# A change to a kernel

A Trainium2 kernel in raw Bass. Each change is traced through the code before it is run; then its result is given, and at the end why.

## The inputs

From the reference program:

~~~python
D_MODEL = 1024
BATCH = 1
SEQ = 512
DEPTH = 2
PLE_DIM = 256
MLA_HEADS = 8
MLA_NOPE = 64
MLA_ROPE = 32
MLA_V = 64
MLA_QK = MLA_NOPE + MLA_ROPE
MLA_Q_LORA = 384
MLA_KV_LORA = 128
ROPE_THETA = 10000.0
Q_BLOCK = 128
FNET_GROUPS = 4
GQA_Q_HEADS = 8
GQA_KV_HEADS = 2
GQA_GROUP = GQA_Q_HEADS // GQA_KV_HEADS
GQA_HEAD_DIM = 64
WINDOW = 128
WIN_BLOCK = 128
FFN_DIM = -(-8 * D_MODEL // (3 * 256)) * 256
RMS_EPS = 1e-6
IN_SPLITS = (MLA_Q_LORA, MLA_KV_LORA, MLA_ROPE,
             GQA_Q_HEADS * GQA_HEAD_DIM, GQA_KV_HEADS * GQA_HEAD_DIM, GQA_KV_HEADS * GQA_HEAD_DIM,
             D_MODEL, D_MODEL, D_MODEL)
IN_COLS = sum(IN_SPLITS)
DEPTH_2 = 1
CHUNK = 64
N_MEM = 256
BRANCH_WIDTH = 512
N_BRANCH = 3
LRU_WIDTH = BRANCH_WIDTH
LRU_BLOCKS = 8
LRU_BLOCK = LRU_WIDTH // LRU_BLOCKS
CONV_WIDTH = 4
LRU_C = 8.0
POOL_WIDTH = BRANCH_WIDTH
POOL_WINDOWS = (2, 4, 8, 16)
POOL_GROUPS = len(POOL_WINDOWS)
POOL_GROUP = POOL_WIDTH // POOL_GROUPS
ATT_HEADS = 8
def setup_inputs(seed=0):
    out = dict(first_inputs(seed))
    for name, value in second_inputs(seed + 1).items():
        if name != "x":
            out[name + "_2"] = value
    return out
def setup_inputs(seed=0):
    import zlib
    import numpy as np
    out = dict(_drawn_inputs(seed))
    spreads = {}
    factors = {'mla_q_norm': 3.863,
     'gqa_sink': 5.128,
     'g_mix_pre_2': 5.053,
     'lru_b_a_2': 8.0,
     'lru_b_x_2': 8.0,
     'pool_scale_2': 8.0,
     'b_gate_2': 8.0,
     'g_mix_post_2': 7.368,
     'g_mem_pre_2': 8.0,
     'g_mem_kv_2': 5.414,
     'g_mem_post_2': 28.584,
     'g_ffn_pre_2': 21.753,
     'g_ffn_post_2': 37.976}
    for name, (base, spread) in spreads.items():
        noise = np.random.default_rng([zlib.crc32(name.encode()), seed]).standard_normal(out[name].shape)
        drawn = base * np.exp(spread * noise) if base else spread * noise
        out[name] = __import__('jax').numpy.asarray(drawn.astype(out[name].dtype))
    for name, factor in factors.items():
        out[name] = (out[name] * factor).astype(out[name].dtype)
    return out
~~~

## The kernel

This version passes the check below. Parts that the changes do not touch are left out, as marked.

~~~python
from contextlib import ExitStack
import numpy as np
import concourse.bass as bass
from concourse import mybir
F32 = mybir.dt.float32
F32R = mybir.dt.float32r
I32 = mybir.dt.int32
ALU = mybir.AluOpType
ACT = mybir.ActivationFunctionType
AX_X = mybir.AxisListType.X
P = 128
S = 512
D = 1024
DEPTH = 2
KD = D // P
ST = S // P
# ... lines 17 to 19 left out
MLA_QK = NOPE + ROPE
Q_LORA, KV_LORA = 384, 128
GROUPS = 4
GW = D // GROUPS
GH = GW // 2
# ... lines 25 to 35 left out
TOPK = 128
BLK = 16
UC = BLK * P
# ... lines 39 to 49 left out
        at = m * (first + second)
# ... lines 51 to 59 left out
TILES = {
    "z1a": plain_tiles(8, 4),
# ... lines 62 to 65 left out
    "am": pair_tiles(8, 4, KD),
    "cm": pair_tiles(8, 4, KD),
    "bm2": pair_tiles(8, 4, KD),
    "wout": plain_tiles(8, KD),
    "gu": pair_tiles(8, 8, KF),
    "dn": down_tiles(),
    "pp": plain_tiles(2, KD),
    "ple": plain_tiles(8, KD),
    "z2": plain_tiles(8, 23),
# ... lines 75 to 80 left out
def end_units(tiles):
    return [max(t) // BLK for t in tiles]
# ... lines 83 to 86 left out
def cols(half):
    return slice(half * HALF, half * HALF + HALF)
# ... lines 89 to 118 left out
def stage(name, A=0, **more):
    c = dict(more)
    if name in TILES or name in ("four1", "four2"):
        rel = releases(name)
        c["U"] = len(rel)
        c["PU"] = sum(kind == "PU" for kind, _ in rel)
        c["T"] = {"four1": 16, "four2": 5, "z1b": 4, "uq": 16 + NO_TILES}.get(name) or len(TILES[name])
    c["A"] = A
    return name, c
STAGES1 = [
    stage("norm1", R=8, SS=4, N=2), stage("z1a", SQ=4, SS=4),
    stage("four1", A=16), stage("four2", A=5), stage("qn", N=2, R=4), stage("bm", A=8),
    stage("z1", A=1), stage("uq", A=16),
    stage("z1b", A=1), stage("mla", I=32, H=16, O=4), stage("gqa", I=32, H=16, O=4),
    stage("am", A=8), stage("cm", A=8, R=8),
    stage("wout", A=8, SS=6, AD=7), stage("post1", N=2, X=16),
# ... lines 135 to 141 stand in the diff
    stage("z2", A=9, R=8), stage("lru", A=12, R=4),
    stage("bm2", A=8), stage("am", A=8), stage("normm", R=8, SQ=8, SS=8, N=1),
    stage("mk"), stage("mv"), stage("dsa", I=32, H=16, O=4), stage("cm", A=8, R=8),
    stage("wout", A=8, SS=6, AD=7), stage("post1", N=2, X=16),
    stage("normh", W=16, SQ=16, Q=2, SS=4, N=2), stage("mq"), stage("mem", I=16, H=4, O=4),
    stage("mo", A=8, SS=6, AD=7), stage("postm", N=2, X=16),
# ... lines 148 to 152 left out
    at, out = dict.fromkeys(KINDS, 0), {}
# ... lines 154 to 158 left out
BASE1, TOTAL1 = bases(STAGES1)
BASE2, TOTAL2 = bases(STAGES2)
# ... lines 161 to 181 left out
class Counts:
    def __init__(self, base, layer):
        self.base, self.layer = base, layer
    def at(self, kind, stage_name, n):
        return self.layer * TOTAL1[kind] + (self.base[stage_name][kind] + n + AHEAD.get(kind, 0))
    def begun(self, kind, n):
        return self.layer * TOTAL1[kind] + n
    def raw(self, u):
        return (self.layer * (TOTAL1["U"] // 2) + (u // 2 + 1)) * 16
def block_kernel(nc, stream, xT, pT, memT, vec1, gains, cst, pos, out):
    with ExitStack() as ctx:
        def sem(name):
            return ctx.enter_context(nc.semaphore(name))
# ... lines 195 to 203 left out
        res = sb("res", 96, [4, S])
        sg = sb("sg", 104, [2, S])
        sq = sb("sq", 108, [2, S])
# ... lines 207 to 235 left out
        sq_x = ar("sq_x", 48, [KD, S])
# ... lines 237 to 331 left out
        bank = [ctx.enter_context(nc.psum_tensor(f"bank{i}", [P, S], F32)) for i in range(8)]
# ... lines 333 to 335 left out
        HALF_SS, HALF_RSTD = bank[6:8], bank[4:6]
# ... lines 337 to 349 left out
        tile_free = sem("tile_free")
        x_loaded = [sem(f"x_loaded{i}") for i in range(8)]
        gain_loaded = sem("gain_loaded")
        post_ready = sem("post_ready")
        x_ready = sem("x_ready")
        x_summed = sem("x_summed")
# ... lines 356 to 361 stand in the diff
        res_split = sem("res_split")
        sq_ready = sem("sq_ready")
        sq_added = sem("sq_added")
        ss_done = sem("ss_done")
# ... lines 366 to 397 left out
        idx_relu = sem("idx_relu")
        idx_added = sem("idx_added")
        out_done = sem("out_done")
# ... lines 401 to 406 stand in the diff
            return range(max(b - 1, 0), min(b + 2, ST))
        def items_of(a):
            if a["per_tile"] == 2:
# ... lines 410 to 451 left out
        def _(sp):
            sp.dma_start(raw[0][:, :], stream[0]).then_inc(raw_ready[0], 16)
            for half in range(2):
                for i in range(4):
                    k = slice(2 * i, 2 * i + 2)
                    sp.dma_start(x[:, k, cols(half)], xT.rearrange("(k p) s -> p k s", p=P)[:, k, cols(half)]).then_inc(x_loaded[4 * half + i], 16)
# ... lines 458 to 466 left out
        def _(pe):
# ... lines 468 to 482 left out
            def run(c, st, operand, first=0, last=None, width=S, after=None, together=None):
# ... lines 484 to 490 left out
                if together is not None:
                    seen, first = tiles[together][0] // BLK, together + 2
                    pe.wait_ge(lo_ready, c.at("U", st, seen + 1))
                    two = [free_bank(c, st, together + n)[:, 0:width] for n in range(2)]
# ... lines 495 to 539 left out
            def down(c, a_need):
                st = "dn"
                u0 = c.base[st]["U"]
                for u in range(12):
                    pair, part = u // 3, u % 3
# ... lines 545 to 559 left out
            def square_sum(ready, value, src, start, stop, ps=None):
                pe.wait_ge(ready, value)
                ps = SS_BANK if ps is None else ps
                nc.tensor.matmul(ps[:, 0:src.shape[-1]], ones, src, start=start, stop=stop).then_inc(ss_done, 1)
            def tree_sum(c, st, half):
                for j in range(2):
                    square_sum(sq_tree, c.at("Q", st, half + 1), sq8[:, j, cols(half)], j == 0, j == 1, ps=HALF_SS[half])
            def half_sum(c, st, half):
# ... lines 568 to 574 stand in the diff
            def begin(c, st, ending=None):
                u0 = c.base[st]["U"]
                for half in range(2):
                    at = cols(half)
                    for turn, p in enumerate(in_turn(half)):
                        if half == 0:
                            pe.wait_ge(lo_ready, c.at("U", st, p + 1))
                        ps = free_bank(c, st, 2 * half + turn)
                        hi, lo = home(c, u0 + p)
                        for k in range(KD):
                            if turn == 0:
                                pe.wait_ge(raw_split, c.begun("W", KD * half + k + 1))
                            for g in range(2):
# ... lines 588 to 600 stand in the diff
                items = items_of(a)
                for sem_, value in ready:
                    pe.wait_ge(sem_, value)
                def scores(t):
# ... lines 605 to 669 left out
            def merge(c, which, st, need=None, after=None):
                run(c, st, merge_operand(which, st, need), after=after)
# ... lines 672 to 690 left out
            def first_units(c, st, norm_st, before):
                u0 = c.base[st]["U"]
                for half in range(2):
                    at = cols(half)
                    for p in range(2):
# ... lines 696 to 699 left out
                        for k in range(KD):
                            if p == 0:
                                pe.wait_ge(raw_split, c.at("W", norm_st, KD * half + k + 1))
# ... lines 703 to 724 left out
            def first_block(L):
# ... lines 726 to 811 left out
                am = merge_operand(1, "am", lambda k: (o_split, c.at("O", "mla", k + 1)))
# ... lines 813 to 819 left out
                run(c, "ple", lambda n, j: (h_hi[:, j, :], h_lo[:, j, :], (raw_split, c.at("W", "xple", j + 1)) if n == 0 else None),
                    last=4, together=0)
# ... lines 822 to 826 left out
            def after_z2(n):
                if n == 10:
                    pe.wait_ge(act_took, c.at("A", "z2", 5))
# ... lines 830 to 832 left out
                for t in idx_items(n):
                    if t == 0:
                        pe.wait_ge(tile_free, c.at("T", "z2", 9))
# ... lines 836 to 843 left out
            def lru_operand(n, j):
                if n < 4:
                    return pool_hi[:, n, :], pool_lo[:, n, :], (res_split, c.at("R", "z2", 4 + n + 1))
                return ua_hi[:, n % 4, :], ua_lo[:, n % 4, :], (res_split, c.at("R", "z2", n % 4 + 1)) if n < 8 else None
# ... lines 848 to 854 stand in the diff
                return mem_hi[:, j, :], mem_lo[:, j, :], (res_split, c.at("R", "normm", j + 1)) if n == 0 else None
            def mem_kv(t):
                run_blocks(c, "mk", mem_operand, beside("mk", t, 2), N_MEM)
                if 16 <= t < 32:
# ... lines 859 to 883 left out
            for name, cnt in stages:
                table[name] = n
                n += 0 if name == "gu" else cnt.get("R", 0)
            table["all"] = n
# ... lines 888 to 894 stand in the diff
                ends = [0] * 16
            elif st == "four2":
                ends = [0] + [1] * GROUPS
            elif st == "dn":
# ... lines 899 to 908 left out
        def _(act):
# ... lines 910 to 914 left out
            def split_unit(c, st, u, extra=None):
                v = c.base[st]["U"] + u + 2
                if c.base is BASE2 and v >= TOTAL2["U"]:
                    return
                if not is_early(c, v) and not (st in ("z1a", "z2") and u == 0):
                    kind, n = releases(st)[u]
                    act.wait_ge(tile_done if kind == "T" else part_done, c.at(kind, st, n))
                if c.base is BASE1 and 0 <= v - c.base["bm"]["U"] < KD:
                    act.wait_ge(halves_ready, c.layer * KD + (v - c.base["bm"]["U"] + 1))
                else:
                    act.wait_ge(raw_ready[v % 2], c.raw(v))
                if st == "four1":
                    nc.scalar.activation(w_hi[v % 2][:, 0:UC // 2], raw[v % 2][:, 0:UC // 2], ACT.Copy)
                    nc.scalar.activation(wm_hi[:, :], raw[v % 2][:, UC // 2:UC], ACT.Copy).then_inc(hi_ready, 1)
                else:
                    nc.scalar.activation(home(c, v)[0][:, :], raw[v % 2][:, :], ACT.Copy).then_inc(hi_ready, 1)
            def stage_loop(c, st, evac, first=0):
                unit_steps(st, evac, lambda u: split_unit(c, st, u), first)
            def take_hi(c, st, n, a, dst, func=ACT.Copy, src=None, **kw):
# ... lines 934 to 936 left out
                nc.scalar.activation(dst, ps[:, :] if src is None else ps, func, **kw).then_inc(act_took, 1)
            def take_whole(c, st, n, dst, width):
                act.wait_ge(tile_done, c.at("T", st, n + 1))
                nc.scalar.activation(dst, bank[(c.base[st]["T"] + n) % 4][:, 0:width], ACT.Copy).then_inc(tile_free, 1)
            def square_slot(c, st, j):
                if j >= 2:
                    if "AD" in dict(STAGES1 + STAGES2)[st]:
                        act.wait_ge(sq_added, c.at("AD", st, max(j - 2, 1)))
# ... lines 945 to 949 left out
            def squares(c, st, j, src, ready, width=S):
                act.wait_ge(ready[0], ready[1])
                nc.scalar.activation(square_slot(c, st, j)[:, 0:width], src, ACT.Square).then_inc(sq_ready, 1)
# ... lines 953 to 963 left out
            def split_hi(c, st, r, dst, src, ready):
                act.wait_ge(ready[0], ready[1])
                nc.scalar.activation(dst, src, ACT.Copy).then_inc(res_hi, 1)
            def begin_hi(m, half, ready):
                act.wait_ge(ready[0], ready[1])
# ... lines 969 to 975 stand in the diff
            def begun_root(c, half):
                act.wait_ge(ss_done, c.at("SS", "norm1", 2 * half + 2))
                r = rstd[:, 0, cols(half)]
                link(nc.scalar.activation(r, HALF_SS[half][:, 0:HALF], ACT.Ln, bias=EPS, scale=1.0 / D))
# ... lines 980 to 990 stand in the diff
                link(nc.scalar.activation(r, HALF_SS[half][:, 0:HALF], ACT.Ln, bias=EPS, scale=1.0 / D))
                nc.scalar.activation(dst, r, ACT.Exp, scale=-0.5).then_inc(rms_ready, 1)
            def half_squares(c, st, n):
                half, two = (n - 4) // 2, n % 2
                act.wait_ge(sq_added, c.at("AD", st, 3 + two * (2 + 2 * half)))
                act.wait_ge(tile_done, c.at("T", st, n + 1))
                nc.scalar.activation(sq[:, :, cols(half)], bank[(c.base[st]["T"] + n) % 4][:, :].rearrange("p (i s) -> p i s", i=2),
                                     ACT.Square).then_inc(act_took, 1)
            def raw_half(c, st, which, after, half, m):
# ... lines 1000 to 1003 left out
                nc.scalar.activation(sq8[:, m, at], x[:, m, at], ACT.Square).then_inc(sq_ready, 1)
# ... lines 1005 to 1031 left out
            def merge(c, which, st, b_gate=None, extra=None):
                def evac(n):
                    m = n // 2
                    if n % 2 == 0:
                        act.wait_ge(tile_free, c.at("T", st, n - 2))
                        kw = {} if b_gate is None else {"bias": cc("b_gate", 8 * b_gate + m)}
                        take_hi(c, st, n, m, sg[:, m % 2, :], ACT.Sigmoid, **kw)
                    elif st == "bm":
                        if m >= 2:
                            act.wait_ge(tile_free, c.at("T", st, n - 1))
                        act.wait_ge(tile_done, c.at("T", st, n + 1))
                        ps = bank[(c.base[st]["T"] + n) % 4]
                        nc.scalar.activation(sq[:, m % 2, 1:EVEN - 1], ps[:, EVEN:S], ACT.Copy).then_inc(odd_taken, 1)
                    elif st == "cm":
                        r = c.base[st]["R"] + m
                        split_hi(c, st, m, MERGED[which][1][:, m, :], res[:, r % 4, :], (res_ready, result_value(c, st, m)))
                    if n % 2 == 1 and extra is not None:
                        extra(m)
                stage_loop(c, st, evac)
# ... lines 1051 to 1104 left out
            def gate_up(c):
# ... lines 1106 to 1111 left out
                for p in range(2):
                    act.wait_ge(gated, c.at("G", st, p + 1))
                    nc.scalar.activation(a_hi[:, p, :], res[:, p, :], ACT.Copy).then_inc(res_hi, 1)
                with act.Fori(1, KF // 2) as i:
                    for p in range(2):
# ... lines 1117 to 1119 left out
                        nc.scalar.activation(a_hi[:, bass.ds(i * 2 + p, 1), :].rearrange("p a s -> p (a s)"), res[:, p, :], ACT.Copy).then_inc(res_hi, 1)
# ... lines 1121 to 1135 left out
            for half in range(2):
                for m in range(KD):
                    begin_hi(m, half, (x_loaded[4 * half + m // 2], 16))
                    if half == 1 and m % 2 == 1:
                        begin_squares(m // 2, half)
                if half == 0:
                    act.wait_ge(raw_ready[1], 16)
                    nc.scalar.activation(w_hi[1][:, :], raw[1][:, :], ACT.Copy).then_inc(hi_ready, 1)
# ... lines 1144 to 1149 stand in the diff
                act.dma_start(vec[:, :], vec1[bass.ds(L, 1)].rearrange("a p n -> (a p) n")).then_inc(vec_loaded, 16)
                act.dma_start(p_f[:, :, :], pT[bass.ds(L, 1)].rearrange("a (k p) s -> p (a k) s", p=P)).then_inc(p_loaded, 16)
                norm_begun(c, "z1a", 4)
                def evac_four1(n):
# ... lines 1154 to 1162 left out
                    squares(c, "z1a", j, cq[:, j, :], (tile_free, c.at("T", "z1a", 4 - j // 2)))
# ... lines 1164 to 1214 left out
                def gate_am(n):
                    if n % 2 == 0:
                        act.wait_ge(tile_free, c.at("T", "am", n - 2))
# ... lines 1218 to 1222 left out
                act.wait_ge(p_loaded, L * 16 + 16)
# ... lines 1224 to 1231 left out
                def ple_gate(n):
                    act.wait_ge(tile_free, c.at("T", "ple", n - 1))
                    take_hi(c, "ple", n, n, sg[:, n % 2, :] if n < 4 else res[:, n - 4, :], ACT.Sigmoid)
                def ple_squares(n):
                    if n < 4:
                        squares(c, "ple", n, e[:, n, :], (tile_free, c.at("T", "ple", n + 1)))
# ... lines 1238 to 1246 stand in the diff
                    if n % 2 == 1:
                        split_unit(c, "ple", n // 2)
                ple_gate(4)
                split_unit(c, "ple", 2)
                ple_squares(4)
                ple_gate(5)
                log_table()
                ple_squares(5)
                half_root(c, "ple", 0, 3, HALF_RSTD[0][:, 0:HALF])
# ... lines 1256 to 1271 stand in the diff
                        begin_squares(m // 2, 1)
                assert chain["n"] <= CHAIN_PER_LAYER
                act.sem_inc(achain, CHAIN_PER_LAYER - chain["n"])
            for L in range(DEPTH):
                first_block(L)
# ... lines 1277 to 1284 left out
            def evac_z2(n):
# ... lines 1286 to 1298 left out
                for t in idx_items(n):
# ... lines 1300 to 1303 left out
                    nc.scalar.activation(sq[:, t % 2, 0:w], SCORES[t % 2][:, 0:w], ACT.Relu).then_inc(idx_relu, 1)
# ... lines 1305 to 1326 left out
            def split_ya(m):
                if 1 <= m <= 4:
                    split_hi(c, "lru", m - 1, ya_hi[:, m - 1, :], ua[:, m - 1, :], (res_ready, result_value(c, "lru", m - 1)))
                if m == KD - 1:
                    act.wait_ge(tile_done, c.at("T", "bm2", 16))
# ... lines 1332 to 1335 left out
            def norm_mem(m):
# ... lines 1337 to 1339 left out
                elif m == 5:
                    root("normm", c, KD, N_MEM, D, dst=mem_rstd[:, :])
                elif m == 6:
                    for j in range(4):
                        mem_split(j)
            merge(c, 2, "am", 0, norm_mem)
# ... lines 1346 to 1351 stand in the diff
                    take_whole(c, "mv", rows, mv[:, rows, :], S)
                if t in (23, 31):
                    split_unit(c, "mv", (t - 23) // 8)
            attention(c, "dsa", also=evac_mem)
            merge(c, 2, "cm", 2)
# ... lines 1357 to 1370 left out
        def _(dve):
# ... lines 1372 to 1376 left out
            def split_unit(c, st, u):
                v = c.base[st]["U"] + u + 2
                if c.base is BASE2 and v >= TOTAL2["U"]:
                    return
                dve.wait_ge(hi_ready, c.at("U", st, u + 3))
                if st == "four1":
                    half = slice(0, UC // 2)
                    nc.vector.tensor_tensor(w_lo[v % 2][:, half], raw[v % 2][:, half], w_hi[v % 2][:, half].bitcast(F32), ALU.subtract)
                    nc.vector.tensor_tensor(wm_lo[:, :], raw[v % 2][:, UC // 2:UC], wm_hi[:, :].bitcast(F32), ALU.subtract).then_inc(lo_ready, 1)
                else:
                    hi, lo = home(c, v)
                    nc.vector.tensor_tensor(lo[:, :], raw[v % 2][:, :], hi[:, :].bitcast(F32), ALU.subtract).then_inc(lo_ready, 1)
                if c.base is BASE1 and 0 <= v + 1 - c.base["bm"]["U"] < KD:
                    fold_weights(c, v + 1)
# ... lines 1391 to 1401 left out
            def take_lo(c, st, n, a, dst, hi, width=S):
                dve.wait_ge(act_took, c.at("A", st, a + 1))
                nc.vector.tensor_tensor(dst, ps_of(c, st, n)[:, 0:width], hi.bitcast(F32), ALU.subtract).then_inc(tile_free, 1)
            def copy_out(c, st, n, a, dst, src, wait_act=True):
# ... lines 1406 to 1409 left out
                nc.vector.tensor_copy(dst, src(ps_of(c, st, n))).then_inc(tile_free, 1)
            def scale_out(c, st, n, dst, factor):
                dve.wait_ge(tile_done, c.at("T", st, n + 1))
                nc.vector.tensor_scalar(dst, ps_of(c, st, n)[:, :], factor, None, ALU.mult).then_inc(tile_free, 1)
# ... lines 1414 to 1416 left out
            def result_slot(c, st, m):
# ... lines 1418 to 1420 left out
                return res[:, r % 4, :]
            def begin_lo(m, half, value):
                at = cols(half)
                dve.wait_ge(raw_hi, value)
                nc.vector.scalar_tensor_tensor(out=raw_x_lo[:, m, at], in0=x[:, m, at], scalar=g_in[:, m:m + 1],
# ... lines 1426 to 1436 stand in the diff
                        split_unit(c, st, 1)
                    elif what == "h":
                        if n == 0:
# ... lines 1440 to 1483 left out
            def raw_lo(c, st, which, half, m):
                g = (vv if which == 1 else cc)(RAW_NORMS[which, st], m)
                at = cols(half)
                dve.wait_ge(raw_hi, c.at("W", st, KD * half + m + 1))
                nc.vector.scalar_tensor_tensor(out=h_lo[:, m, at], in0=x[:, m, at], scalar=g, in1=h_hi[:, m, at].bitcast(F32),
                                               op0=ALU.mult, op1=ALU.subtract).then_inc(raw_split, 1)
            def add_squares(c, st, half):
                at = cols(half)
                dve.wait_ge(sq_ready, c.at("SQ", st, KD * half + KD))
                link(nc.vector.tensor_tensor(sq8[:, 0:4, at], sq8[:, 0:4, at], sq8[:, 4:8, at], ALU.add))
                nc.vector.tensor_tensor(sq8[:, 0:2, at], sq8[:, 0:2, at], sq8[:, 2:4, at], ALU.add).then_inc(sq_tree, 1)
            def half_out(c, st, n):
                half, two = (n - 4) // 2, n % 2
# ... lines 1497 to 1530 left out
            def merge(c, which, st, order, extra=None):
                merged = MERGED[which][0]
                def evac(n):
                    if n % 2 == 0:
                        return
                    m = n // 2
                    dve.wait_ge(act_took, c.at("A", st, m + 1))
                    dve.wait_ge(tile_done, c.at("T", st, n + 1))
                    ps = ps_of(c, st, n)
                    if st == "bm":
                        dve.wait_ge(odd_taken, c.layer * KD + (m + 1))
                        odd = sq[:, m % 2, :]
                        nc.vector.tensor_tensor(merged[:, m, 0:EVEN], ps[:, 0:EVEN], odd[:, 0:EVEN], ALU.add)
                        link(nc.vector.tensor_tensor(merged[:, m, S - 1:EVEN - 1:-1], ps[:, 1:EVEN - 1], odd[:, 1:EVEN - 1], ALU.subtract))
                        nc.vector.tensor_tensor(merged[:, m, :], merged[:, m, :], sg[:, m % 2, :], ALU.mult).then_inc(tile_free, 2)
                    elif order == 0:
                        nc.vector.tensor_tensor(merged[:, m, :], ps[:, :], sg[:, m % 2, :], ALU.mult).then_inc(tile_free, 2)
                    else:
                        r = rstd[:, m % 2, :]
                        nc.vector.tensor_tensor(r, ps[:, :], sg[:, m % 2, :], ALU.mult).then_inc(tile_free, 2)
                        dve.wait_ge(tile_free, c.at("T", st, n + 1))
                        if order == 1:
                            link(nc.vector.tensor_tensor(merged[:, m, :], merged[:, m, :], r, ALU.add))
                        else:
                            dst = result_slot(c, st, m)
                            nc.vector.tensor_tensor(dst, merged[:, m, :], r, ALU.add).then_inc(res_ready, 1)
                    if extra is not None:
                        extra(m)
                stage_loop(c, st, evac)
# ... lines 1560 to 1568 left out
            def split_piece(c, st, u, piece):
                v = c.base[st]["U"] + u + 2
                dve.wait_ge(hi_ready, c.at("U", st, u + 3))
                at = slice(piece * UC // 2, (piece + 1) * UC // 2)
                ins = nc.vector.tensor_tensor(w_lo[v % 2][:, at], raw[v % 2][:, at], w_hi[v % 2][:, at].bitcast(F32), ALU.subtract)
                if piece == 1:
                    ins.then_inc(lo_ready, 1)
            def attention(c, st, bias=None, sink=False, also=None):
# ... lines 1577 to 1579 left out
                for t in range(len(items) + 2):
                    if t < len(items):
# ... lines 1582 to 1585 left out
                        if a["biased"]:
# ... lines 1587 to 1591 left out
                            if sink:
                                dve.wait_ge(sink_set, c.layer * len(items) + (t + 1))
# ... lines 1594 to 1623 left out
            def gate_up(c):
                st = "gu"
                t0, u0 = c.base[st]["T"], c.base[st]["U"]
                for half in range(2):
                    dve.wait_ge(rms_ready, c.at("N", "norm2", half + 1))
                    for p in range(2):
# ... lines 1630 to 1632 left out
                        nc.vector.tensor_tensor(res[:, p, cols(half)], ps[:, cols(1)], rstd[:, 0, cols(half)], ALU.mult).then_inc(tile_free, 1)
# ... lines 1634 to 1636 left out
                for p in range(2):
                    dve.wait_ge(act_took, c.at("A", st, p + 1))
                    nc.vector.tensor_tensor(res[:, p, :], res[:, p, :], sg[:, p, :], ALU.mult).then_inc(gated, 1)
                dve.wait_ge(gated, c.at("G", st, 2))
                split_unit(c, st, 1)
                with dve.Fori(1, KF // 2) as i:
                    for p in range(2):
# ... lines 1644 to 1648 left out
                        nc.vector.tensor_tensor(res[:, p, :], bank[(t0 + 2 * p + 1) % 4][:, :], rstd[:, 0, :], ALU.mult).then_inc(tile_free, 1)
                        dve.wait_ge(tile_free, c.at("T", st, 2 * p + 2) + i * 4)
                        dve.wait_ge(act_took, c.at("A", st, p + 1) + i * 2)
                        nc.vector.tensor_tensor(res[:, p, :], res[:, p, :], sg[:, p, :], ALU.mult).then_inc(gated, 1)
# ... lines 1653 to 1656 left out
            def rotate(ps, dst, last):
                link(nc.vector.tensor_tensor(rope_t[0][64:96, :], ps[64:96, :], cs[64:96, :], ALU.mult))
                link(nc.vector.tensor_tensor(rope_t[1][64:96, :], ps[96:P, :], cs[96:P, :], ALU.mult))
                link(nc.vector.tensor_tensor(dst, rope_t[0][64:96, :], rope_t[1][64:96, :], ALU.add))
            def first_low(v, hi, lo):
                dve.wait_ge(hi_ready, v + 1)
                nc.vector.tensor_tensor(lo[:, :], raw[v][:, :], hi[:, :].bitcast(F32), ALU.subtract).then_inc(lo_ready, 1)
            first_low(0, *second)
# ... lines 1665 to 1675 stand in the diff
                chain["n"], chain["base"] = 0, L * CHAIN_PER_LAYER + start_steps
                norm_begun(c, "z1a", cq, [("o", 0), ("o", 1), ("h", 0), ("h", 1), ("unit", 1), ("h", 2), ("h", 3), ("o", 2), ("o", 3)])
                def evac_four1(n):
                    g, t = n // ST, n % ST
# ... lines 1680 to 1700 left out
                dve.wait_ge(vec_loaded, L * 16 + 16)
# ... lines 1702 to 1707 left out
                def evac_z1(n):
                    if n == 0:
                        dve.wait_ge(sin_ready, L + 1)
# ... lines 1711 to 1738 left out
                for b in range(ST):
                    n = len(windowed(b)) * P
                    off = P if b == 0 else 0
                    dve.wait_ge(dist_ready, L * ST + (b + 1))
# ... lines 1743 to 1753 left out
                def add_am(n):
                    if n % 2 == 1:
                        m = n // 2
                        r = rstd[:, m % 2, :]
                        dve.wait_ge(act_took, c.at("A", "am", m + 1))
                        dve.wait_ge(tile_done, c.at("T", "am", n + 1))
                        nc.vector.scalar_tensor_tensor(out=r, in0=sg[:, m % 2, :], scalar=1.0, in1=ps_of(c, "am", n)[:, :],
                                                       op0=ALU.add, op1=ALU.mult).then_inc(tile_free, 2)
                        dve.wait_ge(tile_free, c.at("T", "am", n + 1))
# ... lines 1763 to 1773 left out
                def x_lo(m):
                    dve.wait_ge(raw_hi, c.at("W", "xple", m + 1))
# ... lines 1776 to 1780 left out
                def gate_ple(n):
                    dve.wait_ge(act_took, c.at("A", "ple", n + 1))
                    dve.wait_ge(tile_free, c.at("T", "ple", n))
                    if n < 4:
                        part, by = e[:, n, :], sg[:, n % 2, :]
                    else:
                        half = (n - 4) // 2
                        two = in_turn(half)[n % 2]
                        part = e[:, 4 + 2 * two:6 + 2 * two, cols(half)]
                        by = res[:, n - 4, :].rearrange("p (i s) -> p i s", i=2)
                    nc.vector.tensor_tensor(part, part, by, ALU.mult).then_inc(tile_free, 1)
# ... lines 1792 to 1798 left out
                for half in range(2):
                    at = cols(half)
                    dve.wait_ge(rms_ready, c.at("N", "post3", half + 1))
                    for m in range(KD + 2):
                        if m < KD:
                            if m >= 2:
# ... lines 1805 to 1819 stand in the diff
                first_block(L)
            c = Counts(BASE2, DEPTH)
            chain["n"], chain["base"] = 0, DEPTH * CHAIN_PER_LAYER + start_steps
            norm_begun(c, "z2", lx, [("o", 0), ("o", 1), ("h", 0), ("h", 1), ("unit", 1)] + [("h", m) for m in range(2, KD)] + [("o", 2), ("o", 3)])
# ... lines 1824 to 1827 left out
            def conv(j):
                dve.wait_ge(tile_free, c.at("T", "z2", 4 - j // 2))
# ... lines 1830 to 1837 left out
            def pool(g):
                src, lo = pz[:, g, :], 1
                for lev in range(g + 1):
                    back = 1 << lev
                    dst = win[lev % 2]
# ... lines 1843 to 1847 left out
                dst = result_slot(c, "z2", 4 + g)
                nc.vector.scalar_tensor_tensor(out=dst, in0=src[:, PADW:PADW + S], scalar=1.0 / POOL_W[g], in1=pz[:, g, PADW:PADW + S],
                                               op0=ALU.mult, op1=ALU.subtract).then_inc(res_ready, 1)
                dve.wait_ge(res_ready, result_value(c, "z2", 4 + g))
            def add_idx(t):
# ... lines 1853 to 1855 left out
                if t == 0:
                    dve.wait_ge(res_ready, result_value(c, "z2", 3))
# ... lines 1858 to 1874 left out
            rounds = [b for b in range(1, ST) for _ in range(TOPK // 8)]
            A_Z2 = {n: n - 4 for n in range(4, 8)} | {9: 4} | {n: n - 9 for n in range(14, 18)}
            def evac_z2(n):
                if n in A_Z2:
                    dve.wait_ge(act_took, c.at("A", "z2", A_Z2[n] + 1))
# ... lines 1880 to 1882 left out
                    elif n >= 14:
                        if n == 14:
                            dve.wait_ge(tile_free, c.at("T", "z2", 14))
                        pool(n - 14)
                elif 10 <= n < 14:
                    if n == 10:
                        dve.wait_ge(pad_ready, 1)
                    copy_out(c, "z2", n, 0, pz[:, n - 10, PADW:PADW + S], lambda ps: ps[:, :], wait_act=False)
# ... lines 1891 to 1894 left out
                else:
                    dst = {8: ki, 22: kk}.get(n)
                    if dst is None:
                        scale_out(c, "z2", n, qd[:, n - 18, :], -ATT["dsa"]["scale"])
                    else:
                        copy_out(c, "z2", n, 0, dst[:, :], lambda ps: ps[:, :], wait_act=False)
# ... lines 1901 to 1916 left out
            def recur(j):
                link(nc.vector.tensor_tensor(li[:, j, :], li[:, j, :], ua[:, j, :], ALU.mult))
                dve.wait_ge(lru_gates, j + 1)
                link(nc.vector.tensor_tensor(li[:, j, :], li[:, j, :], lm[:, j, :], ALU.mult))
                link(nc.vector.tensor_tensor_scan(ua[:, j, :], lr[:, j, :], li[:, j, :], 0.0, ALU.mult, ALU.add))
                nc.vector.tensor_tensor(ua[:, j, :], ua[:, j, :], lg[:, j, :], ALU.mult).then_inc(res_ready, 1)
            dve.wait_ge(idx_added, IDX_ITEMS)
            for b in (0, 2, 3):
                hide(b)
# ... lines 1926 to 1949 stand in the diff
            attention(c, "dsa", lambda h, b: (score[:, b, 0:(b + 1) * P], 1.0), also=evac_mem)
            merge(c, 2, "cm", 2)
            project_norm(c, "wout", "post1", 2, "mix_post", "normh")
# ... lines 1953 to 1970 left out
        def _(pool):
            def split_lo(c, st, m, dst, src, hi):
                pool.wait_ge(res_hi, c.at("R", st, m + 1))
                nc.gpsimd.tensor_tensor(dst, src, hi.bitcast(F32), ALU.subtract).then_inc(res_split, 1)
# ... lines 1975 to 1994 left out
            def add_squares(c, st, ready, kind):
                for j in range(1, KD - 1):
                    pool.wait_ge(ready, c.at(kind, st, j + 1))
                    if j >= 2:
                        pool.wait_ge(sq_added, c.at("AD", st, j - 1))
                    nc.gpsimd.tensor_tensor(sq_acc, sq[:, 0, :] if j == 1 else sq_acc, sq[:, j % 2, :], ALU.add).then_inc(sq_added, 1)
            def half_squares(c, st, half, ready=act_took, kind="A"):
                for j in range(2):
                    pool.wait_ge(ready, c.at(kind, st, 5 + 2 * half))
                    pool.wait_ge(sq_added, c.at("AD", st, 3 + j + 2 * half))
                    nc.gpsimd.tensor_tensor(sq_acc[:, cols(half)], sq_acc[:, cols(half)], sq[:, j, cols(half)], ALU.add).then_inc(sq_added, 1)
            def project_norm(c, st, after, ready=act_took, kind="A"):
                for j in range(1, 4):
                    pool.wait_ge(ready, c.at(kind, st, j + 1))
                    if j >= 2:
                        pool.wait_ge(sq_added, c.at("AD", st, j - 1))
                    nc.gpsimd.tensor_tensor(sq_acc, sq[:, 0, :] if j == 1 else sq_acc, sq[:, j % 2, :], ALU.add).then_inc(sq_added, 1)
                half_squares(c, st, 0, ready, kind)
                for half in range(2):
                    for m in range(KD):
                        pool.wait_ge(post_ready, c.at("X", after, KD * half + m + 1))
                        nc.gpsimd.tensor_tensor(x[:, m, cols(half)], x[:, m, cols(half)], sg[:, m % 2, cols(half)], ALU.add).then_inc(x_ready, 1)
# ... lines 2017 to 2044 left out
            for L in range(DEPTH):
# ... lines 2046 to 2053 left out
                pool.wait_ge(p_hi_ready, L + 1)
# ... lines 2055 to 2060 left out
            pool.wait_ge(tile_done, c.at("T", "z2", 4))
# ... lines 2062 to 2076 left out
def lay_out(inputs):
    f32 = np.float32
    stream = np.zeros((UNITS_PADDED, P, UC), f32)
    at = [0]
# ... lines 2081 to 2090 left out
    def merge(w_in, gate, w, k):
        out = []
        for m in range(KD):
            out += column(w_in, gate + m * P) + column(w, m * P, k)
        return out
# ... lines 2096 to 2121 left out
    def token_units(w):
        two = np.zeros((P, 2 * UC), f32)
# ... lines 2124 to 2130 left out
    for i in range(DEPTH):
# ... lines 2132 to 2141 left out
        first, rest = np.arange(GH), np.concatenate([[GH], np.arange(GW - 1, GH, -1)])
# ... lines 2143 to 2151 left out
        blocks = []
# ... lines 2153 to 2158 left out
        for hd in range(MLA_HEADS):
            src, dst = hd * MLA_QK, hd * P
# ... lines 2161 to 2166 left out
        blocks = []
# ... lines 2168 to 2190 left out
    blocks = []
# ... lines 2192 to 2198 left out
    blocks = [inputs["w_pool_2"][0, g] for g in range(4)]
    for name in ("lru_w_a_2", "lru_w_x_2"):
        for m in range(4):
            two = np.zeros((P, P), f32)
# ... lines 2203 to 2209 left out
    blocks = []
# ... lines 2211 to 2216 left out
    blocks = []
# ... lines 2218 to 2239 left out
    half = ROPE // 2
# ... lines 2241 to 2276 left out
~~~

## The check

Each version is built for the chip and then run in the instruction-level simulator with its race detector on. The run must end, and the outputs must be finite and agree with the reference within bounds. A version can fail by a data race, a semaphore race, a deadlock, NaN or inf, wrong values, a read of memory that it has not written, or a refusal by the build. The simulator fills memory that was never written with NaN and refuses most reads of bytes that still belong to an earlier tile.

## Change 1, to the kernel above

~~~diff
--- before.py
+++ after.py
@@ -135,7 +135,7 @@
     stage("norm2", W=16, SQ=16, Q=2, SS=4, N=2), stage("gu", A=KF, R=KF, G=KF),
     stage("dn", A=8, SS=2, AD=6), stage("post2", N=1, X=8),
     stage("pp", A=8), stage("xple", W=8), stage("ple", A=8, SQ=8, SS=6, AD=7), stage("post3", N=2, X=16),
-    stage("begin", W=16, SQ=8, Q=2),
+    stage("begin", W=16, Q=2),
 ]
 STAGES2 = [
     stage("norm1", R=8, SS=4, N=2),
@@ -356,6 +356,7 @@
         raw_hi = sem("raw_hi")
         raw_split = sem("raw_split")
         sq_tree = sem("sq_tree")
+        x_squared = sem("x_squared")
         gated = sem("gated")
         res_ready = sem("res_ready")
         res_hi = sem("res_hi")
@@ -401,6 +402,8 @@
         block = ctx.enter_context(nc.Block())
         def slope(h):
             return 2.0 ** (-8.0 * (h + 1) / HEADS)
+        def behind(layer):
+            return (Counts(BASE1, layer + 1), "z1a") if layer + 1 < DEPTH else (Counts(BASE2, DEPTH), "z2")
         def in_turn(half):
             return (0, 1) if half == 0 else (1, 0)
         def windowed(b):
@@ -568,7 +571,8 @@
                 square_sum(sq_added, c.at("AD", st, 5 + 2 * half), sq_acc[:, cols(half)], True, False, ps=HALF_SS[half])
                 ready, kind = (sq_ready, "SQ") if st == "ple" else (act_took, "A")
                 for j in range(2):
-                    square_sum(ready, c.at(kind, st, 6 + 2 * half), sq[:, j, cols(half)], False, j == 1, ps=HALF_SS[half])
+                    part = res[:, 0, cols(j)] if st == "ple" and half == 1 else sq[:, j, cols(half)]
+                    square_sum(ready, c.at(kind, st, 6 + 2 * half), part, False, j == 1, ps=HALF_SS[half])
             def project_sum(c, st, ready, kind):
                 square_sum(sq_added, c.at("AD", st, 6), sq_acc, True, False)
                 square_sum(ready, c.at(kind, st, KD), sq[:, 1, :], False, True)
@@ -588,13 +592,12 @@
                                 b = slice((8 * g + k) * P, (8 * g + k + 1) * P)
                                 mm = mac_at(ps[:, cols(g)], hi[:, b], lo[:, b], raw_x_hi[:, k, at], raw_x_lo[:, k, at],
                                             k == 0 and g == 0, k == KD - 1 and g == 1)
-                            if (half, p, k) == (0, 0, 3) and ending is not None:
+                            if (half, turn, k) == (0, 0, KD - 1) and ending is not None:
                                 half_sum(ending, "ple", 1)
-                            if half == 1 and k == 1:
-                                if turn == 0:
+                            for j in (0, 1) if (half, turn, k) in ((0, 1, 6), (1, 0, KD - 1) if ending is None else (1, 1, 3)) else ():
+                                if half == 0:
                                     pe.wait_ge(cst_loaded, 16)
-                                for j in range(2):
-                                    square_sum(sq_tree, c.begun("Q", turn + 1), sq_x[:, j, cols(turn)], j == 0, j == 1, ps=HALF_SS[turn])
+                                square_sum(sq_tree, c.begun("Q", half + 1), sq_x[:, j, at], j == 0, j == 1, ps=HALF_SS[half])
                         mm.then_inc(tile_done, 1)
             def attention(c, st, ready, also=None):
                 a = ATT[st]
@@ -848,7 +851,7 @@
             run(c, "lru", lru_operand)
             merge(c, 2, "bm2", lambda k: (tile_free, c.at("T", "lru", k + 1)))
             def sum_mem(n):
-                for j in range(n - 5, n - 3) if n in (5, 7, 9, 11) else ():
+                for j in range(n - 4, n - 2) if n in (4, 6, 8, 10) else ():
                     square_sum(sq_ready, c.at("SQ", "normm", j + 1), sq[:, j % 2, 0:N_MEM], j == 0, j == KD - 1)
             merge(c, 2, "am", lambda k: (res_split, c.at("R", "lru", k + 1)), after=sum_mem)
             def mem_operand(n, j):
@@ -888,7 +891,7 @@
         def result_value(c, st, m):
             return c.layer * RR1["all"] + ((RR1 if c.base is BASE1 else RR2)[st] + m + 1)
         SPLIT_AT = {"dn": 1}
-        SPLIT_LATER = {"dn": max(end_units(TILES["dn"]))}
+        SPLIT_LATER = {st: max(end_units(TILES[st])) for st in ("dn", "am")}
         POSTED = ("dn",)
         def unit_steps(st, evac, split, first=0):
             if st == "four1":
@@ -969,7 +972,7 @@
                 nc.scalar.activation(raw_x_hi[:, m, cols(half)], x[:, m, cols(half)], ACT.Identity, scale=g_in[:, m:m + 1]).then_inc(raw_hi, 1)
             def begin_squares(m, half):
                 two = slice(2 * m, 2 * m + 2)
-                nc.scalar.activation(sq_x[:, two, cols(half)], x[:, two, cols(half)], ACT.Square).then_inc(sq_ready, 1)
+                nc.scalar.activation(sq_x[:, two, cols(half)], x[:, two, cols(half)], ACT.Square).then_inc(x_squared, 1)
             def begun_hi(c, blocks):
                 for m in blocks:
                     split_hi(c, "norm1", m, h_hi[:, m, :], res[:, (c.base["norm1"]["R"] + m) % 4, :], (res_ready, result_value(c, "norm1", m)))
@@ -980,11 +983,11 @@
                 nc.scalar.activation(BEGUN_RSTD[:, cols(half)], r, ACT.Exp, scale=-0.5)
                 nc.scalar.activation(r, r, ACT.Exp, scale=-0.5).then_inc(rms_ready, 1)
             def norm_begun(c, st, blocks):
-                begun_root(c, 0)
-                split_unit(c, st, 0)
-                begun_root(c, 1)
+                for half in range(2):
+                    begun_root(c, half)
+                begun_hi(c, range(2))
                 split_unit(c, st, 1)
-                begun_hi(c, range(blocks))
+                begun_hi(c, range(2, blocks))
             def half_root(c, st, half, ss, dst):
                 act.wait_ge(ss_done, c.at("SS", st, ss))
                 r = rstd[:, 0, cols(half)]
@@ -1144,6 +1147,7 @@
                     for m in range(KD // 2):
                         begin_squares(m, half)
             log_table()
+            split_unit(Counts(BASE1, 0), "z1a", 0)
             def first_block(L):
                 c = Counts(BASE1, L)
                 chain["n"], chain["base"] = 0, L * CHAIN_PER_LAYER
@@ -1238,9 +1242,11 @@
                     else:
                         half, turn = (n - 4) // 2, n % 2
                         two = in_turn(half)[turn]
-                        act.wait_ge(sq_added, c.at("AD", "ple", 3 + turn * (2 + 2 * half)))
+                        if n < 7:
+                            act.wait_ge(sq_added, c.at("AD", "ple", 3 + turn * 2))
                         act.wait_ge(tile_free, c.at("T", "ple", n + 1))
-                        nc.scalar.activation(sq[:, :, cols(half)], e[:, 4 + 2 * two:6 + 2 * two, cols(half)], ACT.Square).then_inc(sq_ready, 1)
+                        dst = sq[:, :, cols(half)] if n < 7 else res[:, 0, :].rearrange("p (i s) -> p i s", i=2)
+                        nc.scalar.activation(dst, e[:, 4 + 2 * two:6 + 2 * two, cols(half)], ACT.Square).then_inc(sq_ready, 1)
                 for n in range(4):
                     ple_gate(n)
                     ple_squares(n)
@@ -1256,16 +1262,16 @@
                 act.wait_ge(gain_loaded, L * 16 + 32)
                 for m in range(KD):
                     begin_hi(m, 0, (x_ready, c.at("X", "post3", m + 1)))
-                    if m == 3:
-                        split_unit(c, "ple", 3)
+                    if m % 2 == 1:
+                        begin_squares(m // 2, 0)
                 for n in (6, 7):
                     ple_gate(n)
+                split_unit(c, "ple", 3)
                 for n in (6, 7):
                     ple_squares(n)
                 log_table()
                 half_root(c, "ple", 1, 6, HALF_RSTD[1][:, 0:HALF])
-                for m in range(KD // 2):
-                    begin_squares(m, 0)
+                split_unit(*behind(L), 0)
                 for m in range(KD):
                     begin_hi(m, 1, (x_ready, c.at("X", "post3", KD + m + 1)))
                     if m % 2 == 1:
@@ -1346,6 +1352,8 @@
             for j in range(4, KD):
                 mem_split(j)
             def evac_mem(t):
+                if t == 1:
+                    split_unit(c, "am", SPLIT_LATER["am"])
                 after_blocks(c, "mk", beside("mk", t, 2), lambda n: take_whole(c, "mk", n, mk[:, n, :], N_MEM))
                 if t in (27, 31):
                     rows = (t - 27) // 4
@@ -1426,11 +1434,10 @@
                                                in1=raw_x_hi[:, m, at].bitcast(F32), op0=ALU.mult, op1=ALU.subtract).then_inc(raw_split, 1)
             def add_begun(half, value):
                 at = cols(half)
-                dve.wait_ge(sq_ready, value)
+                dve.wait_ge(x_squared, value)
                 link(nc.vector.tensor_tensor(sq_x[:, 0:4, at], sq_x[:, 0:4, at], sq_x[:, 4:8, at], ALU.add))
                 nc.vector.tensor_tensor(sq_x[:, 0:2, at], sq_x[:, 0:2, at], sq_x[:, 2:4, at], ALU.add).then_inc(sq_tree, 1)
             def norm_begun(c, st, dst, order):
-                split_unit(c, st, 0)
                 dve.wait_ge(rms_ready, c.at("N", "norm1", 1))
                 for what, n in order:
                     if what == "unit":
@@ -1665,11 +1672,11 @@
             for half in range(2):
                 for m in range(KD):
                     begin_lo(m, half, KD * half + m + 1)
-                    if half == 1 and m == 2:
-                        add_begun(0, 4)
                 if half == 0:
                     first_low(1, w_hi[1], w_lo[1])
+                    add_begun(0, 4)
             add_begun(1, 8)
+            split_unit(Counts(BASE1, 0), "z1a", 0)
             start_steps = chain["n"]
             def first_block(L):
                 c = Counts(BASE1, L)
@@ -1805,15 +1812,15 @@
                                 dve.wait_ge(x_ready, c.at("X", "post3", KD * half + m - 1))
                             nc.vector.scalar_tensor_tensor(out=sg[:, m % 2, at], in0=e[:, m, at], scalar=vv("ple", m),
                                                            in1=HALF_RSTD[half][:, 0:HALF], op0=ALU.mult, op1=ALU.mult).then_inc(post_ready, 1)
-                        if half == 0 and m == 5:
-                            split_unit(c, "ple", 3)
-                        elif half == 1 and m == 2:
-                            add_begun(0, c.at("SQ", "begin", 4))
                         if m >= 2:
                             begin_lo(m - 2, half, c.at("W", "begin", KD * half + m - 1))
-                    for n in (6, 7) if half == 0 else ():
-                        gate_ple(n)
-                add_begun(1, c.at("SQ", "begin", 8))
+                    if half == 0:
+                        for n in (6, 7):
+                            gate_ple(n)
+                        split_unit(c, "ple", 3)
+                        add_begun(0, KD * (L + 1) + 4)
+                        split_unit(*behind(L), 0)
+                add_begun(1, KD * (L + 1) + 8)
                 assert chain["n"] <= CHAIN_PER_LAYER
                 dve.sem_inc(vchain, CHAIN_PER_LAYER - chain["n"])
             for L in range(DEPTH):
@@ -1926,24 +1933,27 @@
             def leave_out(b):
                 w = (b + 1) * P
                 link(nc.vector.tensor_scalar(score[:, b, 0:w], score[:, b, 0:w], 0.5 * (NEG + TAKEN), FAR, ALU.is_gt, ALU.mult))
-            def some_rounds(at):
-                for i in range(at + 5, min(at + 9, len(rounds))):
+            def some_rounds(first, last):
+                for i in range(first, min(last, len(rounds))):
                     take_top8(rounds[i])
                     if i == len(rounds) - 1 or rounds[i + 1] != rounds[i]:
                         leave_out(rounds[i])
-            merge(c, 2, "bm2", 0, extra=lambda m: recur(m) if m < 4 else some_rounds(4 * m - 16))
+            BM2_ROUNDS = [(5, 11), (11, 17), (17, 22), (22, 27)]
+            merge(c, 2, "bm2", 0, extra=lambda m: recur(m) if m < 4 else some_rounds(*BM2_ROUNDS[m - 4]))
             def am_extra(m):
-                some_rounds(4 * m + 16)
-                if m >= 6:
-                    if m == 6:
+                some_rounds(27 + 4 * m, 31 + 4 * m)
+                if m in (5, 6):
+                    if m == 5:
                         dve.wait_ge(rms_ready, c.at("N", "normm", 1))
-                    for j in range(4 * m - 24, 4 * m - 20):
+                    for j in range(4 * m - 20, 4 * m - 16):
                         dst = result_slot(c, "normm", j)
                         nc.vector.scalar_tensor_tensor(out=dst[:, 0:N_MEM], in0=memf[:, j, :], scalar=cc("mem_kv", j), in1=mem_rstd[:, :],
                                                        op0=ALU.mult, op1=ALU.mult).then_inc(res_ready, 1)
             merge(c, 2, "am", 1, extra=am_extra)
             dve.wait_ge(res_ready, result_value(c, "normm", KD - 1))
             def evac_mem(t):
+                if t in (2, 3):
+                    split_piece(c, "am", SPLIT_LATER["am"], t - 2)
                 after_blocks(c, "mk", t, 2, lambda n: None)
                 if t in (25, 33):
                     split_unit(c, "mv", (t - 25) // 8)
~~~

### Trace

1. Inventory, in diff order.
- `begin` loses SQ=8. A semaphore `x_squared` and the helper `behind` are added.
- PE: `half_sum` reads `res[:, 0, ...]` for ple half 1. The sums in `begin` move to other k and turn values (banks 6 and 7).
- PE: `sum_mem` moves one tile earlier.
- `SPLIT_LATER` gains "am".
- ACT: `begin_squares` increments `x_squared`. `norm_begun` is reordered. z1a/z2 unit 0 is split ahead, in the prelude and at the end of each layer. The last ple squares go to `res[0]`. Ple split 3 and the half 0 squares move.
- ACT: `evac_mem` splits the late am unit at t=1.
- DVE: waits move to `x_squared`. Unit 0 is split ahead. Ple split 3 and the `add_begun` calls move. The bm2/am rounds and the normm results shift. `split_piece` runs at t=2,3.

2. `x_squared` counts. The prelude makes 4+4 increments and is waited at 4 and 8. Layer 0 adds 4+4 and is waited at `KD * (0 + 1) + 4` = 12 and 16. Layer 1 is waited at 20 and 24. All match. The SQ counts of the other stages depend on `AHEAD`, whose definition is left out. No mismatch is visible.

3. Last ple squares. Does n=7 writing `res[:, 0, :]` hit a live reader? `res[0]` held the n=4 gate, read by DVE `gate_ple(4)`. ACT waits for tile_free T 8 first, and that follows gate 4. PE reads `res[:, 0, cols(j)]`, 256 columns, after SQ 8, which is n=7's increment. The first later DVE writer of the slot waits `rms_ready` norm1. That follows ss_done for the begin sums, which PE issues after the ple half-sum. Pool reads n=6 in `sq` at value 7, and n=7 no longer overwrites it. AD 7 still orders Pool before PE. Ordered.

4. PE sums in `begin`. With an `ending`, ple half 1 is summed at (0,0,7), begin half 0 at (0,1,6) and half 1 at (1,1,3). Bank 6 was last read by ACT's `half_root(c, "ple", 0, ...)`. Bank 7 was last read by the ple half 1 root. For half 0, `sq_tree` follows `x_squared` squares issued after the first root. For half 1, it follows squares issued after the second root. ACT is strict FIFO, as the Trainium skill's TensorE page says. Without an `ending`, half 1 is summed at (1,0,7). The increments keep the order ple 6, then norm1 1 to 4.

5. Does that order deadlock? ACT: half 0 `begin_hi` and squares, gates 6 and 7, split 3, squares 6 and 7, root (needs ss 6). PE reaches (0,0,7) with unit 0 (ple split 2) and `raw_split` 8 only. PE turn 1 needs unit 1, split by ACT and DVE after gates 6 and 7, whose tiles precede `begin`. DVE then runs `add_begun(0)`, and its squares were issued before ACT's gates. The chain moves.

6. Unit 2 split ahead. ACT writes `home(c, 2)`. The prelude keeps unit 0 in `second` and unit 1 in `w_hi[1]`, so unit 2 takes slot 0. Slot 0's last reader at a layer end is ple unit 2, whose last tile is n=7 because `in_turn(1)` is (1, 0). ACT waited for T ple 8 in `ple_gate(7)`. DVE follows through `hi_ready`. The count for `behind(L)` continues the same stream, at layer L+1 or (BASE2, DEPTH). No overlap follows from printed lines.

7. `sq_x` half 0 is now written while PE may still run ple tiles 6 and 7 on `h_hi`/`h_lo`. Is its range, `ar("sq_x", 48, [KD, S])`, shared with an operand? The arena lines are left out, so this stays open with no finding.

8. `norm_begun`. ACT runs roots 0 and 1, h0, h1, unit 1, then the rest. DVE order is o0, o1, h0, h1, unit 1, h2. ACT's `res_ready` waits for h0 and h1 come before unit 1 on both sides. It progresses.

9. `sum_mem` and normm. PE sums j=6,7 after n=10. ACT's root comes at m=5 (step n=11). DVE at m=5 waits for it and writes results 0 to 3. At m=6 it writes 4 to 7, while ACT at n=13 splits 0 to 3. ACT's `tile_free` wait at n=12 is for T am 10, supplied by DVE's m=4. The square steps before m=5 are left out, and nothing printed blocks.

10. Rounds. bm2 covers 5 to 26 in (5,11), (11,17), (17,22), (22,27). am covers `27 + 4 * m` up to the 48 rounds, reached at m=5. No gap or repeat.

11. `SPLIT_LATER` now holds "am". `pair_tiles(8, 4, KD)` is 8·12 = 96 blocks, 6 units, and the last end unit is 5. The new text supplies unit 5's split by hand: ACT `split_unit(c, "am", SPLIT_LATER["am"])` at t=1, and DVE `split_piece` at t=2,3. That shows the stage loop no longer makes that split. If it did, the hand-made ones would be duplicates and all U counts would overrun. In STAGES2 the totals balance: loop 5, by hand 1.

12. Is "am" only a STAGES2 stage? No: STAGES1 has `stage("am", A=8)` too, run for L=0 and L=1. ACT's `gate_am` and DVE's `add_am` are evacuations for that stage. The common loop is `unit_steps(st, evac, split, first=0)`, called from `stage_loop` with `st` only. It gets no `c`, so a table keyed by "am" cannot tell BASE1 from BASE2. Neither `gate_am` nor `add_am` gains a split, and the diff adds none between "am" and "cm" in `first_block`. The body of `unit_steps` and the calls for this stage are left out.

13. Follow layer 0. Am units u=0 to 4 are split, u=5 (v = am+7, i.e. cm unit 1) is not. At cm, DVE's `split_unit(c, "cm", 0)` waits `hi_ready` at U cm 3. Without am's increment, ACT's own cm split 0 brings it only to U cm 2. ACT's next split needs a tile release or a load. PE needs `lo_ready` for cm unit 1, which never comes, and DVE is stuck before its next evacuation. SP cannot reload the raw slot. ACT, DVE and PE all stop. Is there a hidden split in the first program? Before the change one would have duplicated the loop's own, so the passing code cannot have had it unless that path bypasses the loop.

14. Weighing. The counters, bank reuse and `res[0]` reuse close. `sq_x` and `AHEAD` rest on unseen lines. The strongest suspicion is the "am" key reaching the first program's am stage with no replacement split, which would stall layer 0 at cm on `hi_ready`/`lo_ready`. The forecast is a hang. It is tempered by the unseen loop body, which may treat that stage apart.

Verdict before the run: it deadlocks (chance of passing: 36 in 100).

### Result

The version passed the check. It also gave the right result on a Trainium2 chip.

## Why change 1 passed

A near version failed with a data race:

~~~text
RaceCondition: Single-core race (core 0)
WRITE(sq_61) without proper synchronization with prior op READ(sq_61) which is Pool instruction #112, but this WRITE is only synchronized with Pool instructions through #111.
Prior Instruction I-20262 :  PL TensorTensor wait:S[sq_added]>=18 out=[dt.float32@rstd_62_set+768:[[1024, 128], [1, 256]]] in=[dt.float32@rstd_62_set+768:[[1024, 128], [1, 256]], dt.float32@sq_61_set+256:[[1024, 128], [1, 256]]] op=AluOpType.add  update:S[sq_added]++1
[cut]
~~~

From that version to this one:

~~~diff
--- before.py
+++ after.py
@@ -136,5 +136,5 @@
     stage("dn", A=8, SS=2, AD=6), stage("post2", N=1, X=8),
     stage("pp", A=8), stage("xple", W=8), stage("ple", A=8, SQ=8, SS=6, AD=7), stage("post3", N=2, X=16),
-    stage("begin", W=16, SQ=8, Q=2),
+    stage("begin", W=16, Q=2),
 ]
 STAGES2 = [
@@ -357,4 +357,5 @@
         raw_split = sem("raw_split")
         sq_tree = sem("sq_tree")
+        x_squared = sem("x_squared")
         gated = sem("gated")
         res_ready = sem("res_ready")
@@ -972,5 +973,5 @@
             def begin_squares(m, half):
                 two = slice(2 * m, 2 * m + 2)
-                nc.scalar.activation(sq_x[:, two, cols(half)], x[:, two, cols(half)], ACT.Square).then_inc(sq_ready, 1)
+                nc.scalar.activation(sq_x[:, two, cols(half)], x[:, two, cols(half)], ACT.Square).then_inc(x_squared, 1)
             def begun_hi(c, blocks):
                 for m in blocks:
@@ -1434,5 +1435,5 @@
             def add_begun(half, value):
                 at = cols(half)
-                dve.wait_ge(sq_ready, value)
+                dve.wait_ge(x_squared, value)
                 link(nc.vector.tensor_tensor(sq_x[:, 0:4, at], sq_x[:, 0:4, at], sq_x[:, 4:8, at], ALU.add))
                 nc.vector.tensor_tensor(sq_x[:, 0:2, at], sq_x[:, 0:2, at], sq_x[:, 2:4, at], ALU.add).then_inc(sq_tree, 1)
@@ -1818,7 +1819,7 @@
                             gate_ple(n)
                         split_unit(c, "ple", 3)
-                        add_begun(0, c.at("SQ", "begin", 4))
+                        add_begun(0, KD * (L + 1) + 4)
                         split_unit(*behind(L), 0)
-                add_begun(1, c.at("SQ", "begin", 8))
+                add_begun(1, KD * (L + 1) + 8)
                 assert chain["n"] <= CHAIN_PER_LAYER
                 dve.sem_inc(vchain, CHAIN_PER_LAYER - chain["n"])
~~~

The fragile place is the ACT order in the first program's `ple` stage. `begin_squares(m // 2, 0)` now runs four times in the `begin_hi` loop, ahead of `ple_squares(6)` and `ple_squares(7)`. All these squares used to increment `sq_ready`. The near version kept that, so four early increments could meet Pool's `pool.wait_ge(ready, c.at(kind, st, 5 + 2 * half))` for half 1, which asks for the seventh `ple` square.

The message shows the result. The Pool read of `sq_61_set+256` waits `sq_added` >= 18, which is `wout` 7 + `dn` 6 + 5: layer 0, `ple`, half 1, j = 0. It is only the prior operation. The later write is not named by instruction. Likely it is ACT's square for n = 6, whose own wait on `sq_added` is at `ple` 3, that is 16, and so does not cover that Pool read; its other wait, on `tile_free`, is for DVE's gate.

This version gives the input squares `.then_inc(x_squared, 1)` and makes `add_begun` wait on it, at `KD * (L + 1) + 4` and `+ 8`: 12 and 16, then 20 and 24, after the prelude's 8. In `ple`, `sq_ready` then counts only the `ple` squares, so value 7 again names the square for n = 6. The deciding rule comes from the code: a counting wait short of the total names an operation only if no other increment can arrive ahead of that operation's own and supply the value in its place. This version passed and was right on the chip; the near version on a chip: not run.

The trace in hindsight. Steps 12 and 13 led to the wrong verdict. Step 12 saw that `stage("am", A=8)` stands in `STAGES1` too, and step 13 assumed that this stage takes its splits through `SPLIT_LATER`. The body of `unit_steps` and the calls for this stage are left out, as step 12 itself said, so the printed lines supported a question and no stall; the run refutes the missing split.

Step 2 checked that the `x_squared` values match and never asked why the semaphore had to be separate. Step 3's claim that "Pool reads n=6 in `sq` at value 7" holds only because of that separation. Step 5 lists the decisive order, half 0 squares before squares 6 and 7, but tests it for deadlock alone. Setting that order beside `5 + 2 * half` and the removed `SQ=8` would have shown the hazard and its closure. The unit slot reasoning of step 6, with `in_turn(1)` as (1, 0), agrees with the code.

To carry over. When a change moves increments of a counting semaphore ahead of others on the same engine, recount each wait on it to see which operation now supplies the value; if the new order differs from the counted order, look for a separate semaphore with its own start value.
